# A change to a kernel

A Trainium2 kernel in raw Bass. Each change is traced through the code before it is run; then its result is given, and at the end why.

## The inputs

From the reference program:

~~~python
D_MODEL = 1024
BATCH = 1
SEQ = 1024
DEPTH = 1
GRID_W = 64
CTX_LEN = 256
HEAD_DIM = 64
A_HEADS = 8
A_KV_HEADS = 2
A_WINDOW = 128
A_BLOCK = 128
B_HEADS = 8
NA_MAX_KH = 8
NA_KW = 16
NA_ROW_BLOCK = 2
A_WIDTH = A_HEADS * HEAD_DIM
A_KV_WIDTH = A_KV_HEADS * HEAD_DIM
B_WIDTH = B_HEADS * HEAD_DIM
MIX_WIDTH = A_WIDTH + B_WIDTH
IN_COLS = A_WIDTH + 2 * A_KV_WIDTH + 3 * B_WIDTH
FFN_HIDDEN = -(-8 * D_MODEL // (3 * 256)) * 256
N_MOD = 6
ROPE_BASE = 10000.0
EPS = 1e-6
CHUNK = 64
N_MIXERS = 4
GLA_HEADS = 4
GLA_DK = (D_MODEL // 2) // GLA_HEADS
GLA_DV = D_MODEL // GLA_HEADS
GLA_GATE_RANK = 16
GLA_TAU = 16.0
GLA_IN = 2 * GLA_HEADS * GLA_DK + 2 * GLA_HEADS * GLA_DV + GLA_GATE_RANK
POOL_WINDOWS = (2, 4, 8, 16)
POOL_GROUPS = len(POOL_WINDOWS)
POOL_GW = D_MODEL // POOL_GROUPS
SSD_DINNER = 2 * D_MODEL
SSD_HEADDIM = 64
SSD_HEADS = SSD_DINNER // SSD_HEADDIM
SSD_GROUPS = 4
SSD_HPG = SSD_HEADS // SSD_GROUPS
SSD_STATE = 128
SSD_CONV = 4
SB_HEADS = 16
def setup_inputs(seed=0):
    out = dict(first_inputs(seed))
    for name, value in second_inputs(seed + 1).items():
        if name != "x":
            out[name + "_2"] = value
    return out
def setup_inputs(seed=0):
    import zlib
    import numpy as np
    out = dict(_drawn_inputs(seed))
    spreads = {}
    factors = {'norm1_g': 3.813,
     'qn_a': 8.0,
     'kn_a': 8.0,
     'sink_a': 8.0,
     'qn_b': 8.0,
     'kn_b': 8.0,
     'rpb_b': 8.0,
     'on_a': 3.027,
     'on_b': 3.03,
     'ffn_norm_w_2': 4.519,
     'final_norm_w_2': 2.851,
     'gla_norm_w_2': 5.305,
     'ffn_conv_b_2': 4.504}
    for name, (base, spread) in spreads.items():
        noise = np.random.default_rng([zlib.crc32(name.encode()), seed]).standard_normal(out[name].shape)
        drawn = base * np.exp(spread * noise) if base else spread * noise
        out[name] = __import__('jax').numpy.asarray(drawn.astype(out[name].dtype))
    for name, factor in factors.items():
        out[name] = (out[name] * factor).astype(out[name].dtype)
    return out
~~~

## The kernel

This version passes the check below. Parts that the changes do not touch are left out, as marked.

~~~python
from contextlib import ExitStack
import numpy as np
import concourse.bass as bass
from concourse import mybir
F = mybir.dt.float32
R = mybir.dt.float32r
BF = mybir.dt.bfloat16
ALU = mybir.AluOpType
ACT = mybir.ActivationFunctionType
AX = mybir.AxisListType.X
KB = 1024
BIG = 1.0e30
# ... lines 13 to 16 left out
V_BMOD, V_N1, V_QA, V_KA, V_QB, V_KB, V_ONA, V_ONB = 0, 48, 56, 57, 58, 59, 60, 64
V_N2, V_MIX, V_FFN, V_FIN, V_GLN, V_CW, V_CB = 68, 76, 84, 92, 100, 108, 240
V_N = 288
M_MOD, M_CMOD, M_G1, M_GC, M_QA, M_QB, M_G2, M_KB, M_RAW = 0, 48, 64, 72, 80, 81, 82, 90, 96
M_N = 144
NPM = 10
LOG_EXP = "natural_log_exp_and_others"
NPAIR, NSLAB, NHID = 22, 44, 22
# ... lines 25 to 32 left out
KT = (4, 4, 3)
A0 = (0, 8, 16)
NU_ = 7 * len(KT)
# ... lines 36 to 47 left out
def down_product(u):
    return DOWN_ORDERS[u // 7][u % 7]
def unit_at(g, p):
    return 7 * g + DOWN_ORDERS[g].index(p)
# ... lines 52 to 59 left out
        self.sem, self.at, self.n = sem, {}, 0
    def mark(self, event):
        self.n += 1
        assert self.at.setdefault(event, self.n) == self.n, event
        return self.sem, 1
    def __call__(self, event):
        return self.sem, self.at[event]
class Landing:
    def __init__(self, sems, per=1):
        self.sems, self.per = sems, per
    def inc(self, n):
        return self.sems[n % len(self.sems)], 16
    def __call__(self, n):
        return self.sems[n % len(self.sems)], 16 * self.per * (n // len(self.sems) + 1)
class Slots:
    def __init__(self, n):
        self.n, self.i, self.of, self.back, self.held = n, 0, {}, [[] for _ in range(n)], None
    def take(self, e, name, *back):
        if self.i % self.n == self.held:
            self.i += 1
        j = self.i % self.n
        self.i += 1
        for signal, event in self.back[j]:
            e.wait_ge(*signal(event))
        self.of[name], self.back[j] = j, list(back)
        return j
class Counting:
    def take(self, *args, **kwargs):
        return self
    activation = matmul = memset = reciprocal = scalar_tensor_tensor = tensor_copy = tensor_reduce = take
    tensor_scalar = tensor_tensor = tensor_tensor_reduce = transpose = preload_act_table_set = dma_start = take
    then_inc = wait_ge = take
# ... lines 92 to 96 left out
for _i, (_kind, _m) in enumerate(PLAN):
# ... lines 98 to 100 left out
def slab_src(T, s):
    kind, m = PLAN[s]
    return T["w_" + kind][m], 1024
def load_src(T, f, r):
    return T["w_" + f + "gu"[r // 2 % 2]][2 * (r // 4) + r % 2], 1024
UNITS = [("q", m, True) for m in range(4)] + [("k", 0, True)] + [("k", m, False) for m in range(4)]
UNITS += [("v", m, False) for m in range(5)] + [("q", m, False) for m in range(4)]
NU = len(UNITS)
# ... lines 109 to 115 stand in the diff
HEADS = []
for _p in range(4):
# ... lines 118 to 123 left out
for _n, (_kind, _h, _p) in enumerate(HEADS):
# ... lines 125 to 139 left out
def build(nc, T, out):
    o = 16512
    def at(name, off, shape, dt):
        return nc.alloc_sbuf_tensor_at(name, shape, dt, offset=off)
    cst = at("cst", o, [128, C_N], F); o += C_N * 4
    vec = at("vec", o, [128, V_N], F); o += V_N * 4
    mv = at("mv", o, [128, M_N], F); o += M_N * 4
# ... lines 147 to 163 left out
    AH = o
    hh = at("hh", o, [128, 8, 1024], R); o += 32 * KB
    hl = at("hl", o, [128, 8, 1024], R); o += 32 * KB
    U = o
# ... lines 168 to 187 left out
    P_QB, P_KA, P_KB, P_V = U, U + 16 * KB, U + 21 * KB, U + 41 * KB
    P_QA, P_CS = U + 66 * KB, U + 82 * KB
    P_SQ, P_RS, P_RP = U + 90 * KB, U + 95 * KB, U + 100 * KB
    mpe = at("mpe", AH, [128, 8, 1024], F)
    mtl = at("mtl", AH + 32 * KB, [128, 8, 1024], F)
    crow = [at(f"crow{z}", a, [128, 1024], F) for z, a in enumerate([P_V, U + 35 * KB])]
    x2h = at("x2h", P_RP, [128, 1024], F)
    mjk = at("mjk", P_RP + 4 * KB, [128, 1024], F)
# ... lines 196 to 201 left out
    vv = at("vv", P_V, [128, 10, 640], F)
    qa = at("qa", P_QA, [128, 4, 1024], F)
    cs = at("cs", P_CS, [128, 2, 1024], F)
    sq = at("sq", P_SQ, [128, 1280], F)
    rs = at("rs", P_RS, [128, 1280], F)
    rp = [at(f"rp{z}", P_RP + 4 * KB * z, [128, 1024], F) for z in range(2)]
# ... lines 208 to 210 left out
    xw = [at(f"xw{k}", P_V + 4 * KB * k + (8 * KB if k > 3 else 0) if k else U + 31 * KB, [128, 1024], F) for k in range(8)]
    wh2 = at("wh2", P_V + 8 * KB, [128, 8, 128], R)
    wl2 = at("wl2", P_V + 12 * KB, [128, 8, 128], R)
# ... lines 214 to 219 stand in the diff
    qx = at("qx", A_W + 8 * KB, [128, 1024], R)
    kh = [at(f"kh{z}", a, [128, 1280], R) for z, a in enumerate([A_RAW, AH + 29 * KB])]
    kl = [at(f"kl{z}", a, [128, 1280], R) for z, a in enumerate([A_RAW + 5 * KB, AH + 41 * KB])]
    osq = at("osq", AH + 62 * KB, [128, 512], F)
    ii = at("ii", AH + 39 * KB, [128, 64], F)
    ot = at("ot", AH + 61 * KB, [128, 2, 128], F)
    vh = at("vh", U + 98 * KB, [128, 2, 10, 128], R)
    bt = [at(f"bt{z}", a, [128, NBIAS], F) for z, a in enumerate([AH + 46 * KB, AH + 52 * KB + 512])]
    cb = crow[0]
    mr = at("mr", P_V + 4 * KB, [128, 3, 1024], F)
    oa = at("oa", P_CS, [128, 8, 512], F)
    ob = at("ob", P_QA, [128, 8, 512], F)
    xt = at("xt", U, [128, 8, 1024], F)
    x2 = at("x2", U + 32 * KB, [128, 1024], F)
    sqt = at("sqt", U + 36 * KB, [128, 2, 1024], F)
# ... lines 235 to 243 left out
    u2 = at("u2", AH + 56 * KB, [128, 4, 512], F)
# ... lines 245 to 263 left out
    def pair_of(x, k, n):
        return mv[:, x:x + 2 * n].rearrange("p (a b) -> p b a", b=n)[:, k, :]
# ... lines 266 to 278 left out
    with ExitStack() as ctx:
        S = [ctx.enter_context(nc.psum_tensor(f"S{i}", [128, 1024], F)) for i in range(3)]
# ... lines 281 to 302 left out
        made, summed, turned = signal("made"), signal("summed"), signal("turned")
# ... lines 304 to 306 left out
        a_set, a_sq, a_ln, a_rs, a_aff = (signal("a_" + n) for n in ("set", "sq", "ln", "rs", "aff"))
# ... lines 308 to 311 left out
        a_mod, d_acc = signal("a_mod"), signal("d_acc")
        d_mod, d_mv, d_xr, d_hh, d_hl, d_ev = (signal("d_" + n) for n in ("mod", "mv", "xr", "hh", "hl", "ev"))
        d_nrm, d_rp, d_set, d_ot, d_nm, d_pl = (signal("d_" + n) for n in ("nrm", "rp", "set", "ot", "nm", "pl"))
        d_rdn, d_mr, d_k, d_osc, d_res, d_y = (signal("d_" + n) for n in ("rdn", "mr", "k", "osc", "res", "y"))
        d_mul, d_dn, d_gz, d_gt, d_kd, d_st = (signal("d_" + n) for n in ("mul", "dn", "gz", "gt", "kd", "st"))
        d_gn, d_tap, d_fin = signal("d_gn"), signal("d_tap"), signal("d_fin")
        a_cp, a_th, a_shift = signal("a_cp"), signal("a_th"), signal("a_shift")
        d_c, d_u, d_s, d_t, d_tl, p_tl = (signal(n) for n in ("d_c", "d_u", "d_s", "d_t", "d_tl", "p_tl"))
        p_xr, p_hl, p_rope, p_k, p_v = (signal("p_" + n) for n in ("xr", "hl", "rope", "k", "v"))
        p_out, p_osc, p_x2, p_gsq = (signal("p_" + n) for n in ("out", "osc", "x2", "gsq"))
        SL, ML = Slots(3), Slots(2)
# ... lines 323 to 350 left out
        def l_row(n):
            landed, i = mod_landing(n)
            return landed(i)
        def mod_weights(n):
            kind, k = MODS[n]
            return mtl[:, k, :] if kind == "scale" else mpe[:, k, :]
# ... lines 357 to 362 left out
        def mod_read(n):
            kind, k = MODS[n]
            return d_mv(("g", k)) if kind == "scale" else a_mod(("shift", k))
# ... lines 366 to 369 left out
        def tile_done(tag, res, k, c=None):
# ... lines 371 to 377 stand in the diff
            return 8 * (1 + g + (len(KT) if f == "f2" else 0)) + c
        def down_bank(u, i):
            x = i + (4 if down_product(u) in ((5, 3) if u < 7 else (5, 3, 7, 4)) else 0)
            return S[x // 2][:, HALF[x % 2]] if x < 6 else M[x - 6][:, :]
# ... lines 382 to 388 stand in the diff
        def given_up(f, t):
# ... lines 390 to 419 left out
        def tensor_program(e):
            def step(w, name, kt, mm, k, j, hi, lo, cx=None, each=None, parts=(0, 1, 2)):
                for n in parts:
# ... lines 423 to 425 left out
                    first, last = k == 0 and n == 0, k == kt - 1 and n == 2
# ... lines 427 to 515 left out
            i.then_inc(*summed.mark("ms"))
            def mod_block(kind, k):
                n = MODS.index((kind, k))
                e.wait_ge(*mod_loaded(n))
                if n >= 2:
                    e.wait_ge(*a_mod(("row", n - 2)))
                w = mod_weights(n)
                for x in range(8):
                    i = e.matmul(M[n % 2][0:2, 0:128], csl[:, 2 * x:2 * x + 2], w[:, 128 * x:128 * x + 128],
                                 start=x == 0, stop=x == 7)
                i.then_inc(*mod_made.mark(n))
            def mod_turn(kind, k):
                n = MODS.index((kind, k))
                e.wait_ge(*a_mod(("row", n)))
                e.wait_ge(*(mod_read(n - 2) if n >= 2 else a_ln("ms")))
                e.matmul(mod_sum(kind, k), mt[0:2, n % 4, :], ID[0:2, 0:2], start=True, stop=True).then_inc(*turned.mark(("mod", n)))
            mod_block("scale", 0)
            mod_block("shift", 0)
            mod_turn("scale", 0)
            mod_turn("shift", 0)
            mod_block("scale", 1)
            mod_block("shift", 1)
            e.wait_ge(*d_set("crow"))
            for u in range(2):
                SL.take(e, u, (d_ev, u))
# ... lines 541 to 555 stand in the diff
                    if k == 7:
                        i.then_inc(*made.mark(u))
            SL.back[0] = [(a_mod, ("shift", 6)), (a_mod, ("shift", 7))]
            ML.back = [[(a_mod, ("row", 8))], [(a_mod, ("row", 9))]]
            def unit_sums(u, j=None):
                kind, m, rope = UNITS[u]
                if u == NU - 2:
                    SL.i = 0
                if kind == "v":
                    j = SL.take(e, ("sum", u), (a_vv, u))
                    e.wait_ge(*d_ev(("c", u)))
                    src = vt if m % 2 else sq
                    e.wait_ge(*d_ev(u))
                    for i in range(8):
                        e.transpose(S[j][:, 128 * i:128 * i + 128], src[:, 128 * i:128 * i + 128], ID)
                    e.transpose(context_sum(u)[:, 0:128], src[:, 1024:1152], ID)
                    e.transpose(context_sum(u)[:, 128:256], src[:, 1152:1280], ID).then_inc(*turned.mark(u))
                    return
                if j is None:
                    j = SL.take(e, ("sum", u), (a_ln, u))
                if kind == "k":
                    e.wait_ge(*d_ev(("c", u)))
                blk = cst[:, C_BLK:C_BLK + 128]
                e.wait_ge(*a_sq(u))
                e.matmul(S[j][:, 0:512], blk, sq[:, 0:512], start=True, stop=True)
                i = e.matmul(S[j][:, 512:1024], blk, sq[:, 512:1024], start=True, stop=True)
                if kind == "k":
                    i = e.matmul(context_sum(u), blk, sq[:, 1024:1280], start=True, stop=True)
                i.then_inc(*summed.mark(u))
            def context_sums():
                for signal_, event in ML.back[0]:
                    e.wait_ge(*signal_(event))
                e.wait_ge(*d_acc("context"))
                e.matmul(M[0][:, 0:256], ONE, xcs[:, 0, :], start=True, stop=True).then_inc(*summed.mark("msc"))
            def context_back(u):
                if u == CONTEXT:
                    return [(a_ln, "msc")]
                if u == CONTEXT + 1:
                    return ML.back[1]
# ... lines 595 to 605 stand in the diff
                first = s == CONTEXT
                gemm(s, s, (lambda k: a_hh(("inc", k))) if first else None, (lambda k: d_hl(("inc", k // 4))) if first else None,
                     [(d_ev, s)], context_back(s), (hch, hcl) if cx else None, fill)
            SL.i = 2
            last_sum = SL.take(e, ("sum", NU - 1), (a_ln, NU - 1))
# ... lines 611 to 726 left out
            gemm_pair((w0, w0 + 1), (w0, w0 + 1), lambda k: a_hh(("out", k, 1)), lambda k: d_hl(("out", k, 1)),
                      [[(d_res, ("out", 0))], [(d_res, ("out", 1))]],
                      fill=[None] + [lambda k=k: turn_out(k) for k in range(2, 8)], both=5, warm=6)
# ... lines 730 to 923 left out
            for n in range(2, 12):
                w = wv + n
                fill = [None, lambda: decay_z(n - 2), None, None, None, None, lambda: decay_d(n - 2)] if n < 10 else ()
# ... lines 927 to 998 left out
        def scalar_program(e):
# ... lines 1000 to 1018 left out
            for k in range(8):
                e.wait_ge(*l_x(k))
                if k >= 3:
                    e.wait_ge(*d_acc(max(k - 3, 1)))
                e.activation(xq[:, k % 3, :], xw[k][:, :], ACT.Square).then_inc(*a_sq.mark(("ms", k)))
            def mod_row(kind, k):
                n = MODS.index((kind, k))
                e.wait_ge(*mod_made(n))
                if n >= 4:
                    e.wait_ge(*turned(("mod", n - 4)))
                e.activation(mt[0:2, n % 4, :], M[n % 2][0:2, 0:128], ACT.Copy).then_inc(*a_mod.mark(("row", n)))
            e.preload_act_table_set(LOG_EXP)
            split_hi(0)
            e.wait_ge(*summed("ms"))
            e.activation(rs[:, 0:1024], S[SL.of["ms"]][:, :], ACT.Ln, bias=EPS).then_inc(*a_ln.mark("ms"))
            e.wait_ge(*a_ln("ms"))
            e.activation(rs[:, 0:1024], rs[:, 0:1024], ACT.Exp, scale=-0.5).then_inc(*a_rs.mark("ms"))
            split_hi(1)
            mod_row("scale", 0)
            mod_row("shift", 0)
            for k in range(8):
                n = MODS.index(("shift", k))
# ... lines 1041 to 1046 stand in the diff
                e.activation(xw[k][:, :], xw[k][:, :], ACT.Identity, bias=mv[:, M_MOD + k:M_MOD + k + 1],
                             scale=mv[:, M_G1 + k:M_G1 + k + 1]).then_inc(*a_aff.mark(k))
                e.wait_ge(*a_aff(k))
# ... lines 1050 to 1057 stand in the diff
                    e.wait_ge(*l_xc(0))
                    e.activation(flat(xcs[:, :, :]), flat(xc[:, :, :]), ACT.Square).then_inc(*a_sq.mark("msc"))
            def context_root():
                e.wait_ge(*summed("msc"))
                e.activation(rs[:, 1024:1280], M[0][:, 0:256], ACT.Ln, bias=EPS).then_inc(*a_ln.mark("msc"))
                e.wait_ge(*a_ln("msc"))
                e.activation(rs[:, 1024:1280], rs[:, 1024:1280], ACT.Exp, scale=-0.5).then_inc(*a_rs.mark("msc"))
            def context_in(half):
# ... lines 1066 to 1071 stand in the diff
                    e.activation(hch[:, k, :], xc[:, k, :], ACT.Copy).then_inc(*a_hh.mark(("inc", k)))
            def unit_norm(u):
                kind, m, rope = UNITS[u]
                j = SL.of["sum", u]
# ... lines 1076 to 1085 left out
                if u > 0:
                    if UNITS[u - 1][0] != "v":
# ... lines 1088 to 1101 stand in the diff
                if u == VALUES + 1:
                    e.wait_ge(*p_rope(ROPED))
                rs = unit_rs(u)
                i = e.activation(rs[:, 0:1024], S[j][:, :], ACT.Ln, bias=EPS)
                i.then_inc(*a_ln.mark(u))
                last = u
                if kind == "k":
                    last = ("c", u)
                    e.activation(rs[:, 1024:1280], context_sum(u), ACT.Ln, bias=EPS).then_inc(*a_ln.mark(last))
                e.wait_ge(*a_ln(last))
# ... lines 1112 to 1114 left out
            for s in range(2, NU):
# ... lines 1116 to 1118 left out
                    e.activation(qs[0][0:64, :], qa[0:64, 0, :], ACT.Copy).then_inc(*a_k.mark(("q", 0)))
                    e.activation(kh[0][0:64, :], ka[0:64, :], ACT.Copy).then_inc(*a_k.mark(("k", 0)))
# ... lines 1121 to 1126 stand in the diff
                    for n in range(2):
                        e.activation(vh[:, n, :, 0:64], vv[:, :, 64 * n:64 * n + 64], ACT.Copy).then_inc(*a_k.mark(("v", n)))
# ... lines 1129 to 1549 left out
        def vector_program(e):
# ... lines 1551 to 1555 left out
            e.tensor_scalar(one_b, vec[:, V_BMOD + 8:V_BMOD + 16], 1.0, None, ALU.add).then_inc(*d_mv.mark("b"))
# ... lines 1557 to 1559 left out
            for k in range(1, 7):
                if k == 1:
                    e.wait_ge(*a_sq(("ms", 1)))
                    e.tensor_tensor(x2h[:, :], xq[:, 0, :], xq[:, 1, :], ALU.add).then_inc(*d_acc.mark(k))
                    continue
                e.wait_ge(*a_sq(("ms", k)))
                e.wait_ge(*d_acc(k - 1))
                e.tensor_tensor(x2h[:, :], x2h[:, :], xq[:, k % 3, :], ALU.add).then_inc(*d_acc.mark(k))
            e.wait_ge(*turned("crow"))
            for z in range(2):
                i = e.tensor_copy(crow[z][:, :], S[1 + z][:, :])
            i.then_inc(*d_set.mark("crow"))
            def scaled(k):
                if k == 0:
                    e.wait_ge(*a_rs("ms"))
                e.tensor_tensor(xw[k][:, :], xw[k][:, :], rs[:, 0:1024], ALU.mult).then_inc(*d_xr.mark(k))
            last = [None]
            def scale_row(k, z):
                e.wait_ge(*l_row(k - 2))
                if k == 2:
                    e.wait_ge(*d_set("crow"))
                if last[0] is not None:
# ... lines 1582 to 1588 stand in the diff
                    e.wait_ge(*turned(("mod", MODS.index(("scale", k)))))
                    if k == 0:
# ... lines 1591 to 1606 stand in the diff
                        *d_acc.mark(("c", n) if n > 1 else "context"))
            scaled(0)
            gain(0)
            scaled(1)
            scale_row(2, 0)
            low(0)
            gain(1)
            for k in range(2, 8):
# ... lines 1615 to 1625 stand in the diff
            def context_low(half):
                r = slice(4 * half, 4 * half + 4)
                e.wait_ge(*a_hh(("inc", 4 * half + 3)))
                e.tensor_tensor(hcl[:, r, :], xc[:, r, :], hch[:, r, :].bitcast(F), ALU.subtract).then_inc(*d_hl.mark(("inc", half)))
            def unit_take(u):
                kind, m, rope = UNITS[u]
                e.wait_ge(*made(u))
                if kind == "v":
                    d = (vt if m % 2 else sq)[:, :]
                    if m == 0:
                        e.wait_ge(*summed(u - 1))
# ... lines 1637 to 1648 left out
            def unit_norm(u):
# ... lines 1650 to 1659 left out
                e.scalar_tensor_tensor(dst[:, 0:w], dst[:, 0:w], g, unit_rs(u)[:, 0:w], ALU.mult, ALU.mult).then_inc(*d_nrm.mark(u))
            def unit_rope(u):
# ... lines 1662 to 1667 left out
                e.tensor_tensor(x[:, :], x[:, :], cs[:, 1, :], ALU.mult).then_inc(*d_rp.mark(u))
            def mod_rows(s):
                for n in range(mod_rows_before(s), mod_rows_before(s + 1)):
                    r, c = mr[:, n % 3, :], M_RAW + 16 + n
                    e.wait_ge(*l_mr(n))
                    if n > 0:
                        e.wait_ge(*d_mr(n - 1))
# ... lines 1675 to 1681 stand in the diff
                    unit_rope(s - 3)
                if s < NU - 1:
# ... lines 1684 to 1686 left out
                if s == NU - 1:
                    e.wait_ge(*a_k(("q", 0)))
                    e.tensor_tensor(qx[0:64, :], qa[0:64, 0, :], qs[0][0:64, :].bitcast(F), ALU.subtract).then_inc(*d_k.mark(("q", 0)))
                    e.wait_ge(*a_k(("k", 0)))
                    e.wait_ge(*w_lo(NU - 1))
# ... lines 1692 to 1698 stand in the diff
                e.tensor_tensor(mv[:, M_MOD + 16:M_MOD + 48], mv[:, M_RAW + 16:M_RAW + 48], vec[:, V_BMOD + 16:V_BMOD + 48],
                                ALU.add).then_inc(*d_mv.mark("mod"))
                e.wait_ge(*d_mv("mod"))
                e.scalar_tensor_tensor(mv[:, M_G2:M_G2 + 8], mv[:, M_MOD + 32:M_MOD + 40], 1.0, vec[:, V_N2:V_N2 + 8],
                                       ALU.add, ALU.mult).then_inc(*d_mv.mark("g2"))
# ... lines 1704 to 1965 left out
            def down(f, gate, out_half):
                last = len(KT) - 1
# ... lines 1968 to 1974 left out
                def evict(u, i):
# ... lines 1976 to 1980 left out
                    if p in (1, 6):
                        e.wait_ge(*(a_cp((f, "u2", i)) if (p, g) == (6, 0) else d_dn((f, unit_at(g, 1) if p == 6 else unit_at(g - 1, 6), i))))
                        e.tensor_tensor(u2[:, i, :], o, u2[:, i, :], ALU.add).then_inc(*done)
                    elif p == 2:
                        if g == 0:
                            e.wait_ge(*l_xt((8 if f == "f1" else 24) + i))
                        else:
                            e.wait_ge(*d_dn((f, unit_at(g - 1, 2), i)))
                        add(i, 0, o, done)
                    elif p == 5:
                        if g == 0:
                            e.wait_ge(*l_xt((8 if f == "f1" else 24) + 4 + i))
                        else:
                            e.wait_ge(*d_dn((f, unit_at(g - 1, 7), i)))
                        add(i + 4, 1, o, done)
                    elif p == 3:
                        if g > 0:
# ... lines 1998 to 2004 stand in the diff
                            e.wait_ge(*(d_res(("u2", f, i, 2)) if g == last else d_dn((f, unit_at(g - 1, 4), i))))
                        add(i + 4, 0, o, done)
                def rest_u2(u, i):
                    if u == NU_ - 3:
                        e.wait_ge(*d_dn((f, u, i)))
                        e.wait_ge(*d_dn((f, u - 1, i)))
# ... lines 2011 to 2017 stand in the diff
                def weight_sum(g, p, i):
                    w = slice(0, 128 * KT[g])
                    a11, a12, a21, a22, s1 = (wq[c][i][:, w] for c in range(5))
                    if p == 5:
                        for c in (2, 3):
                            e.wait_ge(*l_wq(quarter_index(f, g, c)))
                        e.wait_ge(*(w_lo((f, down_at(unit_at(g - 1, 5), i))) if g else made((f, NP - 1))))
# ... lines 2025 to 2038 left out
                def part_sum(g, p, c):
                    k0, k1 = chunks(7 * g)[c]
                    b11, b12, b21, b22, t1 = (xq_[y][:, k0:k1, :] for y in ("11", "12", "21", "22", "t1"))
                    if p == 5:
                        e.wait_ge(*l_hl(part_index(f, g, 0)))
                        e.wait_ge(*l_hl(part_index(f, g, 2)))
                        if g > 0:
                            e.wait_ge(*d_tl((f, "x", unit_at(g - 1, 5), c)))
                        i_ = e.tensor_tensor(t1, b12, b11, ALU.subtract)
                    elif p == 7:
                        e.wait_ge(*l_hl(part_index(f, g, 3)))
# ... lines 2050 to 2056 stand in the diff
                        e.wait_ge(*d_tl((f, "x", 7 * g + 1, c)))
                        e.wait_ge(*d_t((f, "sum", g, 6, c)))
                        i_ = e.tensor_tensor(b21, b21, b11, ALU.subtract)
                    i_.then_inc(*d_t.mark((f, "sum", g, p, c)))
                def part_x_lo(u, c):
                    k0, k1 = chunks(u)[c]
                    e.wait_ge(*a_th((f, "x", u, c)))
                    e.tensor_tensor(pl[u % 3][:, k0:k1, :], part_raw(u)[:, k0:k1, :], ph[u % 3][:, k0:k1, :].bitcast(F),
                                    ALU.subtract).then_inc(*d_tl.mark((f, "x", u, c)))
                for c in range(2):
                    part_x_lo(1, c)
                for c in range(2):
# ... lines 2069 to 2078 stand in the diff
                            weight_sum(0, (5, 7, 6, 3)[s], i)
                        elif s == 6:
# ... lines 2081 to 2083 left out
                    elif s == 1:
                        weight_sum(g, 6, i)
# ... lines 2086 to 2092 stand in the diff
                            part_sum(0, 7, i - 2)
                        elif (s, i) in ((1, 0), (1, 2)):
# ... lines 2095 to 2105 left out
                    elif g < last:
# ... lines 2107 to 2235 left out
        def gpsimd_program(e):
# ... lines 2237 to 2369 left out
            def part_lo(f, k):
                for part in ("b11", "b12") if k < 4 else ("b21", "b22"):
# ... lines 2372 to 2374 left out
                    e.tensor_tensor(tl[part][:, j, :], src, th[part][:, j, :].bitcast(F), ALU.subtract).then_inc(*p_tl.mark((f, part, j)))
            def part_x_lo(f, u, c):
                k0, k1 = chunks(u)[c]
                e.wait_ge(*a_th((f, "x", u, c)))
                e.tensor_tensor(pl[u % 3][:, k0:k1, :], part_raw(u)[:, k0:k1, :], ph[u % 3][:, k0:k1, :].bitcast(F),
                                ALU.subtract).then_inc(*p_tl.mark((f, "x", u, c)))
            def ffn(f, dn, tag):
# ... lines 2382 to 2387 left out
                for t in range(NF, NP):
                    if t < NP - 2:
                        block_lo(f, t + RING)
                    if t == NP - 4:
                        part_x_lo(f, 0, 0)
                        part_x_lo(f, 0, 1)
                block_lo(f, NP + 4)
# ... lines 2395 to 2402 stand in the diff
                        square(tag, 3)
            ending("f1", w0, "n2")
# ... lines 2405 to 2441 left out
        def sync_program(e):
            def load_slab(s, freed=None):
                src, n = slab_src(T, s)
                if freed is not None:
                    e.wait_ge(*freed)
# ... lines 2447 to 2453 stand in the diff
                    landed, i = mod_landing(6 + k)
                    e.dma_start(mtl[:, k, :], T["w_mod0"][8 + k]).then_inc(*landed.inc(i))
                else:
                    e.dma_start(mpe[:, k, :], T["w_mod0"][k]).then_inc(*l_hl.inc(k))
            e.dma_start(csl[:, :], T["cc"]).then_inc(*l_const.inc(0))
            e.dma_start(cst[:, :], T["cst"]).then_inc(*l_const.inc(0))
            e.dma_start(vec[:, :], T["vec"]).then_inc(*l_const.inc(0))
            for k in range(8):
                e.dma_start(xw[k][:, :], T["xT"][k][:, 0:1024]).then_inc(*l_x.inc(k))
            load_slab(0)
            load_block(0)
            load_block(1)
# ... lines 2466 to 2476 stand in the diff
                    e.wait_ge(*d_mr(n - 3))
                elif n == 1:
                    e.wait_ge(*made(2))
                e.dma_start(mr[:, n % 3, :], T["w_modT"][16 - NPM + n]).then_inc(*l_mr.inc(n))
            def turn_unit(u):
# ... lines 2482 to 2489 left out
                for b in range(8):
                    e.dma_start(turned_rows[16 * b:16 * b + 16, :], rows[16 * (b ^ 1):16 * (b ^ 1) + 16, :]).then_inc(*l_turn.inc(0))
# ... lines 2492 to 2498 stand in the diff
                while s >= 5 and n < min(32, 3 + mod_rows_before(s - 4) if s > 5 else 1):
                    load_mr(n)
                    n += 1
            e.dma_start(snk[:, 0:8], T["sink"].to_broadcast([128, 8])).then_inc(*l_sink.inc(0))
# ... lines 2503 to 2518 left out
            for h in range(2):
                e.dma_start(bt[h][:, :], T["bias"][h]).then_inc(*l_bias.inc(h))
# ... lines 2521 to 2538 left out
            for k in range(8):
                e.dma_start(xt[:, k, :], T["xT"][k][:, 0:1024]).then_inc(*l_xt.inc(k))
            def load_rf(f, r):
# ... lines 2542 to 2544 left out
                e.dma_start(rf[r % 4][:, 0:n], src).then_inc(*l_rf.inc(load_index(f, r)))
            def keep_x(f, res, k):
                e.wait_ge(*d_res(res_event((res, k), k)))
                e.dma_start(T["keep" + f[1]][k], xt[:, k, :]).then_inc(*l_keep.inc(k + (8 if f == "f2" else 0)))
            def store_hidden(f, q, parts=(0, 1)):
                for s in parts:
# ... lines 2551 to 2555 left out
                    e.dma_start(T["hid" + f[1]][a], (pr if f == "f1" else tv)[:, s, :]).then_inc(*l_hid.inc(a + (NHID if f == "f2" else 0)))
            def load_quarter(f, g, c):
                half = c // 2
                a = A0[g] + (KT[g] if c % 2 else 0)
                if g == 0:
                    e.wait_ge(*made((f, AT[NPAIR - 1, 7 if half else 1])))
# ... lines 2562 to 2568 stand in the diff
                            if c != 1:
                                e.wait_ge(*d_t((f, "sum", g - 1, 4 if c == 0 else 6, z)))
# ... lines 2571 to 2573 left out
                src = T["hid" + f[1]][a:a + KT[g], :, HALF[half]].rearrange("a p c -> p a c")
                e.dma_start(dst, src).then_inc(*l_hl.inc(part_index(f, g, c)))
            def load_weights(f, g, c):
                a = 128 * (A0[g] + (KT[g] if c % 2 else 0))
                for i in range(4):
# ... lines 2579 to 2582 left out
                    else:
                        e.wait_ge(*w_lo((f, down_at(unit_at(g - 1, (6, 3, 7, 4)[c]), i))))
# ... lines 2585 to 2587 left out
                    e.dma_start(wq[c][i][:, 0:128 * KT[g]], T["w_d" + f[1]][m][:, a:a + 128 * KT[g]]).then_inc(*l_x.inc(c))
            def load_x(f, k):
                last = NPAIR - 1
                if f == "f1":
                    if k < 4:
                        e.wait_ge(*p_tl((f, "b22", 3)))
# ... lines 2594 to 2620 left out
            def ffn(f):
                last = NPAIR - 1
# ... lines 2623 to 2684 left out
        SL, ML = Slots(3), Slots(2)
# ... lines 2686 to 2795 left out
def kernel(**inputs):
# ... lines 2797 to 2800 left out
    T = {}
    for name, a in arrays.items():
        T[name] = nc.dram_tensor(f"in_{name}", a.shape, mybir.dt.from_np(a.dtype), kind="ExternalInput").ap()
    for name, n in (("spill", 8), ("keep1", 8), ("keep2", 8), ("hid1", NHID), ("hid2", NHID)):
        T[name] = nc.dram_tensor(name, (n, 128, 1024), F).ap()
# ... lines 2806 to 2810 left out
~~~

## The check

Each version is built for the chip and then run in the instruction-level simulator with its race detector on. The run must end, and the outputs must be finite and agree with the reference within bounds. A version can fail by a data race, a semaphore race, a deadlock, NaN or inf, wrong values, a read of memory that it has not written, or a refusal by the build. The simulator fills memory that was never written with NaN and refuses most reads of bytes that still belong to an earlier tile.

## Change 1, to the kernel above

~~~diff
--- before.py
+++ after.py
@@ -109,7 +109,7 @@
 ROPED, VALUES = 4, 13
 CONTEXT = 4
 MODS = [("scale", 0), ("shift", 0), ("scale", 1)] + [("shift", _k) for _k in range(1, 8)]
-MOD_ROWS = {3: 5, 4: 5, 5: 5, 6: 5, 7: 6, 8: 6}
+MOD_ROWS = {_s: 4 for _s in range(2, 10)}
 def mod_rows_before(s):
     return sum(n for t, n in MOD_ROWS.items() if t < s)
 TURNS = [_u for _u in range(NU) if UNITS[_u][2]]
@@ -214,6 +214,8 @@
     xc = at("xc", P_V + 16 * KB, [128, 8, 256], F)
     xq = at("xq", P_KA, [128, 3, 1024], F)
     xcs = at("xcs", P_KA, [128, 8, 256], F)
+    srow = {k: at(f"srow{k}", a, [128, 1024], F) for k, a in
+            enumerate([P_RP, P_SQ, U + 24 * KB, U + 31 * KB, P_V + 4 * KB, AH + 60 * KB], 2)}
     pp = at("pp", AH, [128, 3, 896], F)
     pt = at("pt", AH + 11 * KB, [128, 2, 2, 7, 128], R)
     qs = [at(f"qs{z}", a, [128, 1024], R) for z, a in enumerate([A_W, AH + 25 * KB])]
@@ -371,7 +373,9 @@
             if tag not in ("nm", "out"):
                 return d_res(res if c is None else (res, c))
             f = "f1" if tag == "nm" else "f2"
-            return d_res((f, "x", k)) if k < 4 else d_dn((f, NU_ - 2 if c == 1 else NU_ - 1, k - 4))
+            if k < 4:
+                return d_res((f, "x", k))
+            return d_res(("u2", f, k - 4, 1)) if c == 1 else d_dn((f, NU_ - 1, k - 4))
         def quarter_index(f, g, c):
             return 4 * (g + (len(KT) if f == "f2" else 0)) + c
         def part_index(f, g, c):
@@ -382,7 +386,7 @@
         def part_raw(u):
             return xq_[{1: "11", 2: "21", 5: "t1", 3: "22", 6: "11", 7: "12", 4: "21"}[down_product(u)]]
         def part_lo_done(f, u, c):
-            return (p_tl if down_product(u) in (1, 3) else d_tl)((f, "x", u, c))
+            return (d_tl if u else p_tl)((f, "x", u, c))
         def quarter(q, p):
             x = AT[q, p] % 6
             return S[x // 2][:, HALF[x % 2]]
@@ -541,15 +545,17 @@
                 e.wait_ge(*w_hi(u))
                 e.wait_ge(*w_lo(u))
             for k in range(8):
+                if 1 <= k < 7:
+                    mod_turn("shift", k + 1)
+                if 1 <= k < 6:
+                    mod_block("shift", k + 2)
                 e.wait_ge(*a_hh(("in", k)))
                 for u in range(2):
                     step(u, u, 8, 128, k, SL.of[u], hh, hl, parts=(0, 1))
                 if k == 0:
                     mod_turn("scale", 1)
-                if k < 7:
-                    mod_turn("shift", k + 1)
-                if k < 6:
-                    mod_block("shift", k + 2)
+                    mod_turn("shift", 1)
+                    mod_block("shift", 2)
                 e.wait_ge(*d_hl(("in", k)))
                 for u in range(2):
                     i = step(u, u, 8, 128, k, SL.of[u], hh, hl, parts=(2,))
@@ -595,11 +601,12 @@
                 return [(a_vv, u - 2) if UNITS[u - 2][0] == "v" else (a_ln, ("c", u - 2))]
             for s in range(2, NU):
                 fill = [None] * 8
-                fill[5 if s == 2 else 3] = lambda: unit_sums(s - 1)
+                fill[4 if s == 2 else 3] = lambda: unit_sums(s - 1)
                 if s == 2:
-                    first_sum = SL.take(e, ("sum", 0), (a_ln, 0))
                     fill[0] = context_sums
-                    fill[1] = lambda: unit_sums(0, first_sum)
+                    fill[1] = lambda: unit_sums(0)
+                if s == 3:
+                    SL.i = 1
                 if s == NU - 1:
                     SL.i = 1
                 cx = UNITS[s][0] != "q"
@@ -1041,6 +1048,8 @@
                 e.wait_ge(*turned(("mod", n)))
                 e.activation(pair_of(M_MOD, k, 48), mod_sum("shift", k), ACT.Identity,
                              bias=vec[:, V_BMOD + k:V_BMOD + k + 1]).then_inc(*a_mod.mark(("shift", k)))
+                if 1 <= k < 7:
+                    mod_row("shift", k + 1)
                 e.wait_ge(*d_xr(k))
                 e.wait_ge(*d_mv(("g", k)))
                 e.wait_ge(*a_mod(("shift", k)))
@@ -1050,8 +1059,7 @@
                 e.activation(hh[:, k, :], xw[k][:, :], ACT.Copy).then_inc(*a_hh.mark(("in", k)))
                 if k == 0:
                     mod_row("scale", 1)
-                if k < 7:
-                    mod_row("shift", k + 1)
+                    mod_row("shift", 1)
                 if k == 6:
                     split_hi(2)
                 if k == 5:
@@ -1066,6 +1074,8 @@
                 for k in range(4 * half, 4 * half + 4):
                     if k == 0:
                         e.wait_ge(*d_xr("context"))
+                    if k % 4 == 0:
+                        e.wait_ge(*d_mv(("gc", half)))
                     e.activation(xc[:, k, :], xc[:, k, :], ACT.Identity, bias=mv[:, M_CMOD + k:M_CMOD + k + 1],
                                  scale=mv[:, M_GC + k:M_GC + k + 1]).then_inc(*a_aff.mark(("c", k)))
                     e.wait_ge(*a_aff(("c", k)))
@@ -1088,14 +1098,14 @@
                         e.wait_ge(*summed(u - 1))
                     else:
                         e.wait_ge(*turned(u - 1))
+                if u == 0:
+                    e.wait_ge(*d_mod((3, 1)))
                 e.activation(sq[:, 0:w], dst[:, 0:w], ACT.Square).then_inc(*a_sq.mark(u))
                 if u == NU - 1:
                     return
                 if u == 0:
                     context_root()
                     e.preload_act_table_set("natural_log")
-                if u in (1, 2):
-                    context_in(u - 1)
                 e.wait_ge(*summed(u))
                 if u > 0:
                     e.wait_ge(*d_nrm(max(v for v in range(u) if UNITS[v][0] != "v")))
@@ -1121,6 +1131,8 @@
                 unit_norm(s - 1)
                 if s + 2 < NU:
                     split_hi(s + 2)
+                if s in (2, 3):
+                    context_in(s - 2)
                 if s == VALUES:
                     e.wait_ge(*a_vv(VALUES - 1))
                     e.wait_ge(*p_rope(ROPED))
@@ -1582,7 +1594,7 @@
                     e.wait_ge(*d_mod(last[0]))
                 last[0] = (k, z)
                 c = (M_MOD, M_CMOD)[z] + 8 + k
-                e.tensor_tensor_reduce(mjk[:, :], mtl[:, k, :], crow[z][:, :], 1.0, 0.0, ALU.mult, ALU.add,
+                e.tensor_tensor_reduce(mjk[:, :], srow[k][:, :], crow[z][:, :], 1.0, 0.0, ALU.mult, ALU.add,
                                        mv[:, c:c + 1]).then_inc(*d_mod.mark(last[0]))
             def gain(k):
                 if k < 2:
@@ -1591,16 +1603,25 @@
                         e.wait_ge(*d_mv("b"))
                     x = mod_sum("scale", k)
                 else:
-                    e.wait_ge(*d_mod((k, 1)))
-                    x = pair_of(M_MOD, 8 + k, 48)
+                    e.wait_ge(*d_mod((k, 0)))
+                    e.scalar_tensor_tensor(mv[:, M_G1 + k:M_G1 + k + 1], mv[:, M_MOD + 8 + k:M_MOD + 9 + k], mv[:, M_RAW + k:M_RAW + k + 1],
+                                           vec[:, V_N1 + k:V_N1 + k + 1], ALU.add, ALU.mult).then_inc(*d_mv.mark(("g", k)))
+                    return
                 e.scalar_tensor_tensor(pair_of(M_G1, k, 8), x, mv[:, M_RAW + k:M_RAW + k + 1],
                                        vec[:, V_N1 + k:V_N1 + k + 1].to_broadcast([128, 2]), ALU.add, ALU.mult).then_inc(*d_mv.mark(("g", k)))
             def low(k):
                 e.wait_ge(*a_hh(("in", k)))
                 e.tensor_tensor(hl[:, k, :], xw[k][:, :], hh[:, k, :].bitcast(F), ALU.subtract).then_inc(*d_hl.mark(("in", k)))
-            def context_squares():
-                e.wait_ge(*a_sq("msc"))
-                for n in (4, 2, 1):
+            def context_gain(half, ks):
+                e.wait_ge(*d_mod((ks[-1], 1)))
+                for k in ks:
+                    i = e.scalar_tensor_tensor(mv[:, M_GC + k:M_GC + k + 1], mv[:, M_CMOD + 8 + k:M_CMOD + 9 + k], mv[:, M_RAW + k:M_RAW + k + 1],
+                                               vec[:, V_N1 + k:V_N1 + k + 1], ALU.add, ALU.mult)
+                i.then_inc(*d_mv.mark(("gc", half)))
+            def context_squares(*ns):
+                if 4 in ns:
+                    e.wait_ge(*a_sq("msc"))
+                for n in ns:
                     if n < 4:
                         e.wait_ge(*d_acc(("c", 2 * n)))
                     e.tensor_tensor(xcs[:, 0:n, :], xcs[:, 0:n, :], xcs[:, n:2 * n, :], ALU.add).then_inc(
@@ -1615,11 +1636,14 @@
                 scaled(k)
                 if k > 2:
                     scale_row(k, 0)
-                scale_row(k, 1)
+                if k == 7:
+                    scale_row(k, 1)
                 gain(k)
                 low(k - 1)
-            context_squares()
+            context_squares(4)
             low(7)
+            context_squares(2, 1)
+            scale_row(3, 1)
             def context_scaled():
                 e.wait_ge(*a_rs("msc"))
                 e.tensor_tensor(xc[:, :, :], xc[:, :, :], rs[:, 1024:1280].unsqueeze(1).to_broadcast([128, 8, 256]), ALU.mult).then_inc(*d_xr.mark("context"))
@@ -1675,7 +1699,12 @@
                     e.tensor_tensor_reduce(r, r, cb[:, :], 1.0, 0.0, ALU.mult, ALU.add, mv[:, c:c + 1]).then_inc(*d_mr.mark(n))
             unit_take(0)
             unit_take(1)
+            scale_row(2, 1)
+            context_gain(0, (3, 2))
             context_scaled()
+            for k in (4, 5, 6):
+                scale_row(k, 1)
+            context_gain(1, (7, 4, 5, 6))
             unit_norm(0)
             for s in range(2, NU):
                 if s >= 3:
@@ -1692,7 +1721,7 @@
                     e.tensor_tensor(kl[0][0:64, :], ka[0:64, :], kh[0][0:64, :].bitcast(F), ALU.subtract).then_inc(*d_k.mark(0))
                     unit_norm(s - 1)
                 unit_take(s)
-                if s <= 8:
+                if s <= 9:
                     mod_rows(s)
             def mod_rest():
                 e.wait_ge(*d_mr(31))
@@ -1998,7 +2027,7 @@
                             e.wait_ge(*d_dn((f, unit_at(g - 1, 3), i)))
                         add(i, 1, o, done)
                     elif p == 7:
-                        e.wait_ge(*(d_res(("u2", f, i, 1)) if g == last else d_dn((f, unit_at(g, 5), i))))
+                        e.wait_ge(*d_dn((f, unit_at(g, 5), i)))
                         add(i + 4, 1, o, done)
                     else:
                         if g > 0:
@@ -2011,7 +2040,7 @@
                         add(i, 1, u2[:, i, :], d_res.mark((f, "x", i)))
                     elif u == NU_ - 2:
                         e.wait_ge(*d_dn((f, u - 1, i)))
-                        e.wait_ge(*d_dn((f, u - 3, i)))
+                        e.wait_ge(*d_dn((f, u, i)))
                         add(i + 4, 1, u2[:, i, :], d_res.mark(("u2", f, i, 1)))
                         e.wait_ge(*d_dn((f, u - 6, i)))
                         add(i + 4, 0, u2[:, i, :], d_res.mark(("u2", f, i, 2)))
@@ -2050,7 +2079,7 @@
                         e.wait_ge(*d_t((f, "sum", g, 5, c)))
                         i_ = e.tensor_tensor(b12, b22, b12, ALU.subtract)
                     elif p == 6:
-                        e.wait_ge(*p_tl((f, "x", 7 * g, c)))
+                        e.wait_ge(*(d_tl if g else p_tl)((f, "x", 7 * g, c)))
                         e.wait_ge(*d_t((f, "sum", g, 7, c)))
                         i_ = e.tensor_tensor(b11, b12, b11, ALU.add)
                     else:
@@ -2069,10 +2098,8 @@
                     part_sum(0, 5, c)
                 for u, i in DOWN:
                     s, g = u % 7, u // 7
-                    if u == NU_ - 2:
-                        rest_u2(u, i)
                     evict(u, i)
-                    if u == NU_ - 3:
+                    if u >= NU_ - 3 and u < NU_ - 1:
                         rest_u2(u, i)
                     if g == 0:
                         if s < 4:
@@ -2086,7 +2113,7 @@
                         weight_sum(g, 3, i)
                     elif s == 6 and g < last:
                         weight_sum(g + 1, 5, i)
-                    if i in (1, 2) and u + 2 < NU_ and down_product(u + 2) not in (1, 3):
+                    if i in (1, 2) and u + 2 < NU_:
                         part_x_lo(u + 2, i - 1)
                     if g == 0:
                         if s == 0 and i > 1:
@@ -2395,8 +2422,6 @@
                 block_lo(f, NP + 5)
                 for u, i in DOWN:
                     block_lo(f, down_at(u, i) + RING)
-                    if i in (1, 2) and u + 2 < NU_ and down_product(u + 2) in (1, 3):
-                        part_x_lo(f, u + 2, i - 1)
                     if u == NU_ - 3 and i > 0:
                         square(tag, i - 1)
                     elif u == NU_ - 2 and i == 0:
@@ -2447,7 +2472,13 @@
                 e.dma_start(raw[:, s % 3, 0:n], src).then_inc(*l_raw.inc(s))
             def load_row(k):
                 landed, i = mod_landing(k - 2)
-                e.dma_start(mtl[:, k, :], T["w_modT"][k - 2]).then_inc(*landed.inc(i))
+                if k == 2:
+                    e.wait_ge(*summed("ms"))
+                elif k == 4:
+                    e.wait_ge(*d_acc(6))
+                elif k in (5, 6):
+                    e.wait_ge(*d_hl(("in", k - 5)))
+                e.dma_start(srow[k][:, :], T["w_modT"][k - 2]).then_inc(*landed.inc(i))
             def load_block(n):
                 kind, k = MODS[n]
                 if kind == "scale":
@@ -2466,11 +2497,18 @@
             load_slab(1)
             load_block(2)
             load_block(3)
-            for k in range(2, 8):
-                load_row(k)
+            load_row(3)
+            load_block(4)
+            load_row(2)
+            load_block(5)
+            load_row(4)
+            for k in range(4, 8):
                 load_block(2 + k)
+            load_row(7)
             e.dma_start(xc[:, :, :], T["xT"][:, :, 1024:1280].rearrange("a p c -> p a c")).then_inc(*l_xc.inc(0))
             load_slab(2)
+            load_row(5)
+            load_row(6)
             e.dma_start(cs[:, :, :], T["cs"]).then_inc(*l_cs.inc(0))
             def load_mr(n):
                 if n >= 3:
@@ -2492,7 +2530,7 @@
             n = 0
             for s in range(3, FIRST["out"]):
                 if s == 5:
-                    e.wait_ge(*d_hl(("in", 7)))
+                    e.wait_ge(*d_mod((6, 1)))
                 load_slab(s, w_lo(s - 3))
                 if s - 6 in TURNS:
                     turn_unit(s - 6)
@@ -2562,7 +2600,7 @@
                 else:
                     for z in range(2):
                         if c == 3:
-                            e.wait_ge(*p_tl((f, "x", unit_at(g - 1, 3), z)))
+                            e.wait_ge(*d_tl((f, "x", unit_at(g - 1, 3), z)))
                             e.wait_ge(*d_t((f, "sum", g - 1, 7, z)))
                         else:
                             e.wait_ge(*d_tl((f, "x", unit_at(g - 1, {0: 6, 1: 4, 2: 7}[c]), z)))
~~~

### Trace

1. The hunks, in order.
- MOD_ROWS: four rows at each of s = 2..9 (32 in all; the old table also gave 32, over s = 3..8).
- `srow`: six 4 KiB aliases for scale rows 2..7.
- `tile_done`, `part_lo_done`: other events.
- Tensor: mod_turn/mod_block order; SL slots at s = 2 and 3.
- Scalar: mod_row order; `context_in` after `unit_norm` and `split_hi`; new waits on `("gc", half)` and `d_mod((3, 1))`.
- Vector: reduces read `srow`; z = 1 reduces deferred; `context_gain`; split `context_squares`; `mod_rows` up to s = 9; down tail order; low parts for products 1 and 3.
- Gpsimd: those low parts removed.
- Sync: row load order and waits; the s = 5 wait; the c = 3 wait on `d_tl`.

2. The srow bytes, in KiB from U: row 2 at 100..104 (x2h), row 3 at 90..94 (sq), row 4 at 24..28 (xq slot 2), row 5 at 31..35 (xw[0]), row 6 at 45..49 (xw[1]), row 7 at AH+60..64 (hl tile 7, the old place). Each load is tested against its earlier owner:
- Row 2 waits `summed("ms")`, the matmul that ends the use of x2h.
- Row 4 waits `d_acc(6)`. Slot 2 holds squares 2 and 5, read by additions 2 and 5.
- Rows 5 and 6 wait `d_hl(("in", 0))` and `d_hl(("in", 1))`, after the last readers of xw[0] and xw[1].
- Row 3 lands in sq, which no printed line uses before `unit_norm(0)`.

3. Later writers of those bytes. Does Square of unit 0 overwrite row 3 too early? `e.wait_ge(*d_mod((3, 1)))` stands before it. hl tile 7 is written by low(7), behind a_hh(("in", 7)), behind g7, which the vector queue issues after reduce (7, 1). Row 6 shares 45..49 with mr slot 0. Sync waits `d_mod((6, 1))` at s = 5, before load_mr(0), so that pair is ordered. rp is filled from s = 6, after the same wait.

4. Is there a cycle in the loads? Row 5 waits low(0), which the vector queue issues before `scale_row(5, 0)`. Row 6 waits low(1), issued in trip k = 2. The blocks loaded are 0,1,2,3,4,5 and then 6..9, each once. The body of `mod_landing` is left out, so whether rows and blocks share a semaphore cannot be checked.

5. Mod blocks. At k = 0 tensor turns n = 2 and 3 and makes n = 4 after row 2. At k = 1 it turns n = 4, needing row 4. Scalar makes row 4 after shift 1, whose turn is already issued; no cycle. Middle trip k = 4: turn n = 7 needs row 7, from block 7 made at k = 3. Last: block 9 is made at k = 5 and turned at k = 6. `mod_read(n - 2)` still separates reader and writer.

6. SL slots. Units 0 and 1 hold S1 and S2. gemm(2) takes S0 behind a_mod shift 6 and 7; sum 0 takes S1 behind d_ev(0); sum 1 takes S2 behind d_ev(1). At s = 3, i = 1: gemm(3) takes S1 behind a_ln(0), and sum 2 takes S2 behind a_ln(1). gemm(4) takes S0 behind d_ev(2). At s = 16, gemm takes i = 27, slot 0, and sum 15 takes slot 1. At s = 17, gemm takes slot 1 behind a_ln(15) and sum 16 slot 0 behind d_ev(16). Each reuse carries its own `back` list.

7. Context gains. Half 0: columns 0 and 1 come from `pair_of`, and 2 and 3 follow d_mod((2, 1)), issued after (3, 1). Half 1 waits (6, 1), issued last. `context_in` reads them after `d_mv(("gc", half))`. Vector reaches `context_scaled` needing a_rs("msc"), which scalar gives after (3, 1), earlier on the vector queue. That is no cycle.

8. Modulation rows. At s = 2 vector needs rows 0..3. Sync loads row 3 at s = 7, since 3 + mod_rows_before(3) = 7. The old lag was also five (vector s = 3, sync s = 8). At the end, rows 28..31 belong to s = 9, and row 31 is loaded at sync s = 14, because 3 + mod_rows_before(9) = 31 at s = 13.

9. What else lies on cb and mr at that time? cb is crow[0], at 41..45; mr covers 45..57. vv is `at("vv", P_V, [128, 10, 640], F)`, 41..66, over both. The value units are 9..13. Scalar copies unit 9's transposes into vv and marks a_vv. The copy's own lines are left out, but `SL.take(e, ("sum", u), (a_vv, u))` shows that a copy follows each unit's sum slot.

10. Is that copy ordered after row 31? In the old code `mod_rows(8)` preceded `unit_take(9)` on the vector queue, so `d_ev(9)` covered all rows: tensor waits `d_ev(u)`, transposes and marks turned(9), and scalar follows. Now the loop issues `unit_take(s)` and then `if s <= 9: mod_rows(s)`. d_ev(9) is marked before rows 28..31 are reduced. d_nrm(8) is also issued before them. Row 31's DMA into mr slot 1 (49..53) and the reads of cb are then unordered with the vv writes by every printed line.

11. Could another wait close it? `e.wait_ge(*d_mr(31))` is printed only in `mod_rest`, on the vector engine. The ordering formerly came free from queue order, and the diff adds no scalar or tensor wait on d_mr. A guard inside the omitted value branch is not excluded by the print.

12. Down tail. Product 7 of the last group now waits `d_dn(unit_at(g, 5))`. `rest_u2` follows it with waits on d_dn(u - 1) and d_dn(u), then marks ("u2", f, i, 1), which `tile_done` now names. The additions to half 1 form one chain. Product 4 waits mark 2.

13. Low parts. Vector makes part u + 2 for every u, plus unit 1; gpsimd keeps unit 0. `(d_tl if u else p_tl)` matches that, and so do the product 6 wait and the c = 3 load wait.

14. Weighing. Aliases, slots, gains and the down tail close on printed waits. The move of rows 28..31 behind `unit_take(9)` removes the only visible order between the cb/mr accesses and the vv writes. The forecast is a data race at the first value unit, with some room for a guard in omitted lines.

Verdict before the run: it fails with a data race (chance of passing: 42 in 100).

### Result

The version passed the check. It also gave the right result on a Trainium2 chip.

## Why change 1 passed

A near version failed with a data race:

~~~text
RaceCondition: Single-core race (core 0)
READ(mv_51) without proper synchronization with prior op WRITE(mv_51) which is DVE instruction #61, but this READ is only synchronized with DVE instructions through #58.
Prior Instruction I-19725 : DVE TENSOR_TENSOR_REDUCE wait:S[d_mod]>=8 out=[dt.float32@mjk_117_set:[[1024, 128], [1, 1024]], dt.float32@mv_51_set+58:[[144, 128], [1, 1]]] in=[dt.float32@srow2_147_set:[[1024, 128], [1, 1024]], dt.float32@crow1_115_set:[[1024, 128], [1, 1024]], 0, 1] isa_opcode=174 verify=True op_name=TENSOR_TENSOR_REDUCE rd1_en=True subdim=0 shape=CustomDveShape.TTSS imm2=0.0 row=1 perf_max=0 stateful=False 
[cut]
~~~

From that version to this one:

~~~diff
--- before.py
+++ after.py
@@ -1701,9 +1701,9 @@
             unit_take(1)
             scale_row(2, 1)
-            context_gain(0, (2, 3))
+            context_gain(0, (3, 2))
             context_scaled()
             for k in (4, 5, 6):
                 scale_row(k, 1)
-            context_gain(1, (4, 5, 6, 7))
+            context_gain(1, (7, 4, 5, 6))
             unit_norm(0)
             for s in range(2, NU):
~~~

The weak point is the deferred context column. On the vector queue `d_mod` is marked in the order (2,0), (3,0), (4,0), (5,0), (6,0), (7,0), (7,1), (3,1), (2,1), then (4,1), (5,1), (6,1), so the values are 1 to 12. `context_gain` waits only once, on `e.wait_ge(*d_mod((ks[-1], 1)))`. The last name in `ks` must therefore be the reduce issued last.

With `(3, 2)` the wait is for 9 and covers both columns. With `(7, 4, 5, 6)` it is for 12 and covers all four.

The near version wrote `(2, 3)` and so waited for 8, the mark of (3,1). The message's writer carries `wait:S[d_mod]>=8`, reads `srow2` and `crow1`, and writes `mv` column 58. That column is `M_CMOD + 8 + 2`, so the writer is reduce (2,1), mark 9. The reader is likely the gain of k = 2, issued right behind it. `(4, 5, 6, 7)` had the same fault, waiting for 7 while marks 10 to 12 were needed; no run reached it.

The rule comes from the message and a skill page: queue order on VectorE does not make a same-engine read after write safe. The Trainium skill's VectorE page measured stale reads in a close pattern, a [P,1] `tensor_reduce` result used as the next operation's scalar operand; here the column is a tensor input. The near version on a chip: not run.

The trace in hindsight. Step 11's inference and the forecast of step 14 went wrong. Steps 9 and 10 hold as statements about the printed lines: the overlap of `vv` with `cb` and `mr` is real, and rows 28 to 31 do now follow `unit_take(9)`. Step 11 then treated "the diff adds no scalar or tensor wait on d_mr" as a missing order, although step 9 had noted that the copy's own lines are not printed. The older order might have been held twice, once by the queue and once by a wait beside the copy. The pass shows that some order exists, but not which line gives it. The printed lines supported only an open question there, not the verdict.

Step 7 had the deciding facts right: "(2, 1)), issued after (3, 1)" and "(6, 1), issued last". Step 14 gave them no weight and never named `ks[-1]` as the new wait most easily got wrong. The printed call order of `scale_row(7, 1)`, `scale_row(3, 1)`, `scale_row(2, 1)` and the loop over 4, 5, 6 settles it. The recounts of the row lag, the `srow` bytes and the slots hold.

To carry over. When reduces are deferred or reordered and one wait stands for several of them, list the semaphore marks in issue order and check that the wait names the last one issued, even on the same VectorE queue.
